# A change to a kernel

A Trainium2 kernel in Tile. Each change is traced through the code before it is run; then its result is given, and at the end why.

## The inputs

From the reference program:

~~~python
D_MODEL = 1024
BATCH = 1
SEQ = 512
DEPTH = 2
N_EVEN = (DEPTH + 1) // 2
N_ODD = DEPTH // 2
RMS_EPS = 1e-6
A_HEADS = 8
A_KV_HEADS = 2
A_HEAD_DIM = 64
A_WINDOW = 128
B_HEADS = 4
B_KEY_DIM = 64
B_VAL_DIM = 128
B_GATE_RANK = 16
B_GATE_TAU = 16.0
B_CHUNK = 64
C_HEADS = 8
C_HEAD_DIM = 128
C_BLOCK = 256
C_TOPK = 3
C_ROW_BLOCK = 128
REL_BUCKETS = 32
REL_MAX_DIST = 128
REL_HEADS = 8
MOE_GROUPS = 4
MOE_EXPERTS_PER_GROUP = 8
MOE_EXPERTS = MOE_GROUPS * MOE_EXPERTS_PER_GROUP
MOE_TOPK = 2
MOE_HIDDEN = 512
MOE_ROW_BLOCK = 128
EVEN_SPLITS = (A_HEADS * A_HEAD_DIM, A_KV_HEADS * A_HEAD_DIM, A_KV_HEADS * A_HEAD_DIM,
               B_HEADS * B_KEY_DIM, B_HEADS * B_KEY_DIM, B_HEADS * B_VAL_DIM,
               B_HEADS * B_VAL_DIM, B_GATE_RANK)
EVEN_IN = sum(EVEN_SPLITS)
EVEN_MIX = A_HEADS * A_HEAD_DIM + B_HEADS * B_VAL_DIM
ODD_MIX = C_HEADS * C_HEAD_DIM
kernel_name = 'hybrid_swa_gla_moba_hmoe_block'
_drawn_inputs = setup_inputs
def setup_inputs(seed: int = 0) -> dict:
    key = jax.random.key(seed)
    ks = iter(jax.random.split(key, 32))
    D = D_MODEL
    def nrm(shape, s):
        return jax.random.normal(next(ks), shape, jnp.float32) * s
    return {
        'x': nrm((BATCH, SEQ, D), 1.0),
        'c': nrm((BATCH, D), 1.0),
        'rel_bias': nrm((REL_BUCKETS, REL_HEADS), 0.5),
        'ada_w': nrm((DEPTH, D, 6 * D), 0.5 * D ** -0.5),
        'ada_b': nrm((DEPTH, 6 * D), 0.02),
        'norm1_w': 1.0 + nrm((DEPTH, D), 0.05),
        'norm2_w': 1.0 + nrm((DEPTH, D), 0.05),
        'even_w_in': nrm((N_EVEN, D, EVEN_IN), D ** -0.5),
        'even_w_out': nrm((N_EVEN, EVEN_MIX, D), EVEN_MIX ** -0.5),
        'a_q_norm': 1.0 + nrm((N_EVEN, A_HEAD_DIM), 0.05),
        'a_k_norm': 1.0 + nrm((N_EVEN, A_HEAD_DIM), 0.05),
        'a_sinks': nrm((N_EVEN, A_HEADS), 0.5),
        'b_gate_up': nrm((N_EVEN, B_GATE_RANK, B_HEADS * B_KEY_DIM), B_GATE_RANK ** -0.5),
        'b_gate_bias': nrm((N_EVEN, B_HEADS * B_KEY_DIM), 0.1),
        'b_out_norm': 1.0 + nrm((N_EVEN, B_VAL_DIM), 0.05),
        'odd_w_in': nrm((N_ODD, D, 3 * ODD_MIX), D ** -0.5),
        'odd_w_out': nrm((N_ODD, ODD_MIX, D), ODD_MIX ** -0.5),
        'c_q_norm': 1.0 + nrm((N_ODD, C_HEAD_DIM), 0.05),
        'c_k_norm': 1.0 + nrm((N_ODD, C_HEAD_DIM), 0.05),
        'moe_w_group': nrm((DEPTH, D, MOE_GROUPS), D ** -0.5),
        'moe_b_group': nrm((DEPTH, MOE_GROUPS), 0.01),
        'moe_w_expert': nrm((DEPTH, D, MOE_EXPERTS), D ** -0.5),
        'moe_b_expert': nrm((DEPTH, MOE_EXPERTS), 0.01),
        'moe_w1': nrm((DEPTH, MOE_EXPERTS, D, MOE_HIDDEN), D ** -0.5),
        'moe_w3': nrm((DEPTH, MOE_EXPERTS, D, MOE_HIDDEN), D ** -0.5),
        'moe_w2': nrm((DEPTH, MOE_EXPERTS, MOE_HIDDEN, D), MOE_HIDDEN ** -0.5),
    }
def setup_inputs(seed=0):
    import zlib
    import numpy as np
    out = dict(_drawn_inputs(seed))
    spreads = {}
    factors = {'a_q_norm': 8.0,
     'a_k_norm': 7.074,
     'a_sinks': 46.208,
     'b_gate_bias': 4.244,
     'b_out_norm': 4.119,
     'c_q_norm': 8.0,
     'c_k_norm': 8.0,
     'moe_b_group': 8.0,
     'moe_b_expert': 7.882}
    for name, (base, spread) in spreads.items():
        noise = np.random.default_rng([zlib.crc32(name.encode()), seed]).standard_normal(out[name].shape)
        drawn = base * np.exp(spread * noise) if base else spread * noise
        out[name] = jnp.asarray(drawn.astype(out[name].dtype))
    for name, factor in factors.items():
        out[name] = (out[name] * factor).astype(out[name].dtype)
    return out
~~~

## The kernel

This version passes the check below. Parts that the changes do not touch are left out, as marked.

~~~python
from contextlib import ExitStack
from collections import deque
import concourse.bass as bass
import concourse.tile as tile
from concourse import mybir
from concourse._compat import with_exitstack
F32 = mybir.dt.float32
F32R = mybir.dt.float32r
BF16 = mybir.dt.bfloat16
I32 = mybir.dt.int32
AF = mybir.ActivationFunctionType
OP = mybir.AluOpType
AX = mybir.AxisListType
DRAM = bass.MemoryType.DRAM
PSUM = bass.MemoryType.PSUM
P = 128
D = 1024
T = 512
KT = D // P
NT = T // P
E = 32
WIN = 64
HID = 512
NEG = -1.0e30
BIG = 4096.0
GSPLIT = 2
COMB_END = ((), (), (), (0, 2), (4, 6), (1, 3), (5, 7), ())
COMB = ((), (), (), (), (0, 2), (), (4, 6), ())
class Ring:
    def __init__(self, nc):
        self.nc = nc
        self.free = deque()
# ... lines 33 to 35 left out
    def add(self, tiles, kind):
        for t in tiles:
            self.free.append((t, kind))
        self.pump()
    def drop(self, kind):
        self.free = deque(f for f in self.free if f[1] != kind)
        assert all(v[1] != kind for v in self.loaded.values())
    def push(self, key, fill, kinds="AB"):
        self.pending.append((key, fill, kinds))
    def pump(self):
        while self.pending:
            key, fill, kinds = self.pending[0]
            slot = next((f for f in self.free if f[1] in kinds), None)
            if slot is None:
                return
            self.free.remove(slot)
            self.pending.popleft()
            fill(slot[0])
            self.loaded[key] = slot
    def get(self, key):
        self.pump()
        return self.loaded[key][0]
    def done(self, key):
        self.free.append(self.loaded.pop(key))
        self.pump()
@with_exitstack
def tile_hybrid_block(ctx, tc, a, out):
    nc = tc.nc
    V, S, G, PE, SP = nc.vector, nc.scalar, nc.gpsimd, nc.tensor, nc.sync
    def pool(stack, name, bufs=1, side="left", space=None):
        kw = dict(name=name, bufs=bufs)
        if space is not None:
# ... lines 68 to 77 left out
    ident, umat, slotrow, down32, below = cf[:, 0:128], cf[:, 128:256], cf[:, 256:384], cf[:, 384:416], cf[:, 416:544]
# ... lines 79 to 86 left out
    wr = cst.tile([P, KT, 36], F32, name="wr")
    br = cst.tile([P, 36], F32, name="br")
    def load_small():
        G.dma_start(sinkb, a["a_sinks"][0:1, :].broadcast_to([P, 8]))
        G.dma_start(farb, a["rel_bias"][31:32, :].broadcast_to([P, 8]))
    def load_router(l):
        S.dma_start(wr[:, :, 0:4], a["moe_w_group"][l].rearrange("(k p) g -> p k g", p=P))
        S.dma_start(wr[:, :, 4:36], a["moe_w_expert"][l].rearrange("(k p) g -> p k g", p=P))
        S.dma_start(br[:, 0:4], a["moe_b_group"][l:l + 1, :].broadcast_to([P, 4]))
        S.dma_start(br[:, 4:36], a["moe_b_expert"][l:l + 1, :].broadcast_to([P, 32]))
# ... lines 97 to 101 left out
    base = cst.tile([P, 1], F32, name="base")
# ... lines 103 to 107 left out
    ring, aring = Ring(nc), Ring(nc)
    NA, NC, NB = 3, 2, 10
    slots_c = []
    def q_ada_cols(j, c):
        def fill(t):
            SP.dma_start(t, a["ADAC"][4 * j + c])
        ring.push(("adac", j, c), fill, "CTA")
    ada = deque()
    def q_ada(l, j):
        for k in range(KT):
            def fill(t, k=k):
                SP.dma_start(t, a["ada_w"][l, 128 * k:128 * k + 128, 1024 * j:1024 * j + 1024])
            aring.push((l, j, k), fill, "C")
            ada.append((l, j, k))
    slot_of = {key: n for n, key in enumerate(_win_slots())}
    def q_cols(key, n):
        for i in range(KT * n // 2048):
            def fill(t, i=i):
                SP.dma_start(t, a["WIN"][slot_of[key, i]])
            yield (key, i), fill
    def q_wout(l):
        for i in range(4):
# ... lines 130 to 144 stand in the diff
    def plan():
        kvq = list(q_cols("kvq", 512))
        for c in range(4):
            for j in (1, 0):
                q_ada_cols(j, c)
            if c % 2 == 0:
                q_list([kvq[c // 2]])
# ... lines 152 to 164 stand in the diff
        v = sm.tile([P, n], F32, name=f"rv_{tag}")
        y = sm.tile([P, n], F32, name=f"ry_{tag}")
        t = sm.tile([P, n], F32, name=f"rt_{tag}")
        V.tensor_scalar(v, ss, inv, 1e-6, op0=OP.mult, op1=OP.add)
        S.activation(t, v, AF.Ln)
        S.activation(y, t, AF.Exp, scale=-0.5)
        V.scalar_tensor_tensor(t, y, -0.5, y, op0=OP.mult, op1=OP.mult)
        V.tensor_tensor(t, t, v, OP.mult)
        r = y if out is None else out
        V.scalar_tensor_tensor(r, t, 1.5, y, op0=OP.add, op1=OP.mult)
        return r
    acc_of, g1_of, ada_end = {}, [], deque()
# ... lines 177 to 179 left out
    def ada_cols(tmp, ps, condb, quart, j, c):
        key = ("adac", j, c)
        w = ring.get(key).rearrange("p (k c) -> p k c", k=8)
        acc = tmp.tile([P, 256], F32, name="adac", bufs=2)
# ... lines 184 to 195 left out
        ring.done(key)
# ... lines 197 to 203 left out
    def ada_finish(tmp, ps):
        while ada_end:
            lm, j = ada_end.popleft()
            acc, brow = acc_of[lm, j]
            if j in (2, 5):
                p = None
                for h in range(2):
                    hs = slice(512 * h, 512 * h + 512)
                    G.tensor_tensor(acc[0:1, hs], acc[0:1, hs], brow[h], OP.add)
# ... lines 213 to 234 left out
    def ada_step(tmp, ps, n=1):
        for _ in range(n):
# ... lines 237 to 240 left out
            w = aring.get(key)
            if k == 0:
                ada_finish(tmp, ps)
                rows = [tmp.tile([1, 512], F32, name="adarow", bufs=2) for _ in range(2 * (j in (2, 5)))]
                for h, row in enumerate(rows):
                    S.dma_start(row, a["ada_b"][lm:lm + 1, 1024 * j + 512 * h:1024 * j + 512 * h + 512])
                acc_of[lm, j] = tmp.tile([P, D], F32, name="adaacc"), rows
# ... lines 248 to 253 left out
            aring.done(key)
            if k == KT - 1:
                ada_end.append((lm, j))
        if not ada:
            ada_finish(tmp, ps)
# ... lines 259 to 263 left out
    for l in range(2):
        s1, s2 = "left", "right"
        with ExitStack() as att:
            hp = pool(att, f"hT{l}", side=s2)
            hTh = hp.tile([P, KT, T], F32R, name=f"hTh{l}")
            hTl = hp.tile([P, KT, T], F32R, name=f"hTl{l}")
            ppP = pool(att, f"ppP{l}", bufs=4, space=PSUM)
            ppA = pool(att, f"ppA{l}", bufs=4, space=PSUM)
            com = pool(att, f"com{l}", side=s2)
            sm = pool(att, f"sm{l}", bufs=4, side=s2)
            g1_of.append(com.tile([P, D], F32, name="g1"))
            def split_w(src):
                hi = com.tile([P, 512], F32R, name="whi", bufs=2)
                lo = com.tile([P, 512], F32R, name="wlo", bufs=2)
                S.copy(hi, src)
                G.tensor_tensor(lo, src, hi.bitcast(F32), OP.subtract)
                return hi, lo
            def tiles_first(first, high, low):
                for i in range(NT):
                    high(i, slice(128 * i, 128 * i + 128))
                    if not first:
                        low(i, slice(128 * i, 128 * i + 128))
                for i in range(NT * first):
                    low(i, slice(128 * i, 128 * i + 128))
            def proj_tok(key, n_ada):
                banks = [ppP.tile([P, 512], F32, name="pp") for _ in range(NT)]
                for k in range(KT):
                    hi, lo = split_w(ring.get((key, k // 4)).rearrange("p (k c) -> p k c", k=4)[:, k % 4, :])
# ... lines 292 to 296 left out
                    if k % 4 == 3:
                        ring.done((key, k // 4))
                return banks
            def proj_T(get, m, n_ada):
                bank = ppP.tile([P, 512], F32, name="pp")
                for q in range(2):
                    hi = com.tile([P, 4, 128], F32R, name="whi", bufs=2)
                    lo = com.tile([P, 4, 128], F32R, name="wlo", bufs=2)
                    src = get(q)
                    S.copy(hi[:, :, 0:m], src)
                    G.tensor_tensor(lo[:, :, 0:m], src, hi[:, :, 0:m].bitcast(F32), OP.subtract)
# ... lines 308 to 314 left out
            def head_norm(src, nh, hd, dst):
                sq = com.tile([P, 512], F32, name="sq", bufs=2)
                S.activation(sq[:, 0:nh * hd], src, AF.Square)
                st = sm.tile([P, nh], F32, name=f"st{nh}")
                V.tensor_reduce(st, sq[:, 0:nh * hd].rearrange("p (h d) -> p h d", h=nh), axis=AX.X, op=OP.add)
                r = rsqrt(sm, st, nh, 1.0 / hd, f"h{nh}")
                V.tensor_tensor(dst, src.rearrange("p (h d) -> p h d", h=nh),
                                r.unsqueeze(2).broadcast_to([P, nh, hd]), OP.mult)
# ... lines 323 to 326 left out
            if l == 0:
                per = pool(att, "per0", side=s1)
                oAh = per.tile([P, 4, T], F32R, name="oAh")
                oAl = per.tile([P, 4, T], F32R, name="oAl")
                vb = per.tile([P, NT, 512], F32, name="vb")
                kbT = per.tile([P, 2, T], F32, name="kbT")
                qbT = per.tile([P, 2, T], F32, name="qbT")
# ... lines 334 to 336 left out
            else:
                qkp = pool(att, "qk1", side=s2)
                per = pool(att, "per1", side=s1)
                qg1 = qkp.tile([P, 4, T], F32, name="qg1")
                kg1 = qkp.tile([P, 4, T], F32, name="kg1")
                oA = [per.tile([P, 4, T], F32R, name=f"o{n}") for n in ("Ah", "Al")]
                strip1 = per.tile([P, 4, 256], F32, name="strip1")
            with ExitStack() as ln:
                tmp = pool(ln, f"lnt{l}", side=s1)
                if l == 0:
                    rowsb = tmp.tile([45, P], F32, name="rowsb")
                    SP.dma_start(rowsb, a["ROWS"])
                    SP.dma_start(cf, a["CF"][:, 0:544])
                    condb = tmp.tile([P, KT, 32], F32, name="condb")
                    quart = tmp.tile([P, 1], F32, name="quart")
                    S.dma_start(quart, a["CF"][:, 544:545])
                    adabr = tmp.tile([96, P], F32, name="adabr")
                    for i in range(NT):
                        (SP, S)[i % 2].dma_start(x_t[:, i, :], a["x"][0, 128 * i:128 * i + 128, :])
                    SP.dma_start(adabr, a["ada_b"].rearrange("l (j p) -> (l j) p", p=P))
                    slots_c += [wA.tile([P, 2048], F32, name=f"wC{i}") for i in range(NC)]
                    slots_a = [wA.tile([P, 2048], F32, name=f"wA{i}") for i in range(NA)]
                    ring.add(slots_c, "C")
                    ring.add([tmp.tile([P, 2048], F32, name=f"wT{i}") for i in range(2)], "T")
                    ring.add(slots_a, "A")
                    relb = tmp.tile([33, 8], F32, name="relb")
                    V.memset(relb, 1.0)
                    G.dma_start(relb[0:32, :], a["rel_bias"])
                    G.dma_start(wab, a["WAB"])
# ... lines 366 to 370 left out
                    S.activation(e8, cols[:, 0:8], AF.Exp, scale=-1.0)
# ... lines 372 to 374 left out
                    V.tensor_copy(condb, cond.unsqueeze(2).broadcast_to([P, KT, 32]))
# ... lines 376 to 381 left out
                xn = tmp.tile([P, NT, D], F32, name="xn")
                for i in range(NT):
                    S.activation(xn[:, i, :], x_t[:, i, :], AF.Square, accum_out=ss[:, i:i + 1])
                with tc.high_priority():
                    r = rsqrt(sm, ss, NT, 1.0 / D, "ln")
                    for h in range(2):
                        hs = slice(512 * h, 512 * h + 512)
                        for i in range(NT):
                            if i % 2:
                                S.activation(xn[:, i, hs], x_t[:, i, hs], AF.Identity, scale=r[:, i:i + 1])
# ... lines 392 to 394 left out
                for k in range(KT):
                    if l == 0 and k % 2 == 0:
                        ada_cols(tmp, ppA, condb, quart, 1, k // 2)
                        ada_cols(tmp, ppA, condb, quart, 0, k // 2)
                    p = transpose_to(ppA, [xn[:, i, 128 * k:128 * k + 128] for i in range(NT)])
                    t = tmp.tile([P, T], F32, name="ht", bufs=2)
                    S.activation(hTh[:, k, :], p, AF.Identity, scale=sc[:, k:k + 1], bias=sh[:, k:k + 1])
                    if l == 0:
                        S.activation(t, p, AF.Identity, scale=sc[:, k:k + 1], bias=sh[:, k:k + 1])
                    else:
                        V.tensor_scalar(t, p, sc[:, k:k + 1], sh[:, k:k + 1], op0=OP.mult, op1=OP.add)
                    (G if k % 2 or l == 0 else V).tensor_tensor(hTl[:, k, :], t, hTh[:, k, :].bitcast(F32), OP.subtract)
                if l == 0:
                    for h in range(2):
                        hs = slice(384 * h, 384 * h + 384)
                        cb = com.tile([33, 512], F32, name="raw", bufs=2)
                        G.dma_start(cb[:, 0:384], a["CB"][:, hs])
# ... lines 412 to 417 left out
            if l == 0:
                load_router(0)
                ring.drop("C")
                ring.drop("T")
# ... lines 422 to 429 left out
            def out_a(c2, oh, ol):
                banks = [ppP.tile([P, 512], F32, name="pp") for _ in range(NT)]
                for k in range(4):
                    w = ring.get(("wo", l, k // 2)).rearrange("p (k c) -> p k c", k=2)[:, k % 2, :]
# ... lines 434 to 471 left out
            def norm2(tmp, i):
# ... lines 473 to 476 left out
                xT = []
# ... lines 478 to 491 left out
            if l == 0:
# ... lines 493 to 553 left out
                with ExitStack() as sw:
# ... lines 555 to 560 left out
                    def swa_a(g2, n):
# ... lines 562 to 581 left out
                        for kv in range(2):
                            for gg in range(2):
                                c4 = 2 * kv + gg
                                S.activation(lg[:, kv, gg, 0:nk], lg[:, kv, gg, 0:nk], AF.Exp,
                                             bias=m4[:, c4:c4 + 1], scale=1.0, accum_out=den[:, c4:c4 + 1])
# ... lines 587 to 597 left out
                    def swa_b(g2, n, lg):
                        nb = 1 if n == 0 else 2
                        pt = swp.tile([P, 2, 2, 256], F32, name="pt", bufs=2)
                        for gg in range(2):
                            p2 = transpose_to(ppA, [lg[:, kv, gg, 128 * b:128 * b + 128]
                                                    for kv in range(2) for b in range(nb)])
                            S.copy(pt[:, :, 0:nb, 128 * gg:128 * gg + 128],
                                   p2[:, 0:256 * nb].rearrange("p (v b q) -> p v b q", v=2, b=nb))
                        po = ppA.tile([P, 512], F32, name="pa")
                        for b in range(nb):
                            for kv in range(2):
                                PE.matmul(po[64 * kv:64 * kv + 64, 0:256],
                                          va[:, n - nb + 1 + b, 64 * kv:64 * kv + 64], pt[:, kv, b, :],
                                          start=(b == 0), stop=(b == nb - 1), skip_group_check=True)
                        hi = oAh[:, 2 * g2:2 * g2 + 2, 128 * n:128 * n + 128]
                        src = po[:, 0:256].rearrange("p (g q) -> p g q", g=2)
                        S.copy(hi, src)
                        V.tensor_tensor(oAl[:, 2 * g2:2 * g2 + 2, 128 * n:128 * n + 128], src, hi.bitcast(F32),
                                        OP.subtract)
                    last = None
                    for n in range(NT):
                        for g2 in range(2):
                            lg = swa_a(g2, n)
                            if last is not None:
                                swa_b(*last)
                            ada_step(com, ppA, 2)
                            last = (g2, n, lg)
                    swa_b(*last)
# ... lines 626 to 628 left out
                srb = gp.tile([P, 4, T], F32, name="srb")
# ... lines 630 to 634 left out
                for c in range(7):
                    i, r0 = c // 2, 64 * (c % 2)
                    p = ppA.tile([P, 512], F32, name="pa")
                    for pr in range(2):
                        for hh in range(2):
                            PE.matmul(p[64 * hh:64 * hh + 64, 128 * pr:128 * pr + 128],
                                      kd[r0:r0 + 64, i, 128 * pr + 64 * hh:128 * pr + 64 * hh + 64],
                                      vb[r0:r0 + 64, i, 256 * pr + 128 * hh:256 * pr + 128 * hh + 128],
                                      start=True, stop=True, skip_group_check=True)
                    for pr in range(2):
                        V.scalar_tensor_tensor(st[:, c + 1, pr, :], st[:, c, pr, :], dec[:, pr, c:c + 1],
                                               p[:, 128 * pr:128 * pr + 128], op0=OP.mult, op1=OP.add)
                for hh in range(4):
                    def get(q, hh=hh):
                        return ring.get(("rb", q)).rearrange("p (k c) -> p k c", k=4)[:, :, 128 * hh:128 * hh + 128]
                    b = proj_T(get, 128, 0)
                    s1t = com.tile([P, 512], F32, name="sq", bufs=2)
                    S.activation(s1t, b, AF.Exp, scale=-1.0)
                    S.activation(s1t, s1t, AF.Ln, bias=1.0, scale=1.0)
                    S.activation(s1t, s1t, AF.Exp, scale=-1.0)
                    V.scalar_tensor_tensor(srb[:, hh, :], b, cols[:, 42:43], s1t, op0=OP.mult, op1=OP.mult)
                for q in range(2):
                    ring.done(("rb", q))
                op_ = pool(glo, "oTB", side=s2)
                oBh = op_.tile([P, 4, T], F32R, name="oBh")
                oBl = op_.tile([P, 4, T], F32R, name="oBl")
                at_of, stg_of = {}, {}
                def gla_a(i):
                    ts = slice(128 * i, 128 * i + 128)
                    at = at_of[i] = gp.tile([P, 4, 128], F32, name="at", bufs=2)
                    pa2 = [ppA.tile([P, 512], F32, name="pa") for _ in range(2)]
                    for hh in range(4):
                        pr, od = hh // 2, hh % 2
                        PE.matmul(pa2[od][:, 128 * pr:128 * pr + 128], kbT[64 * od:64 * od + 64, pr, ts],
                                  qbT[64 * od:64 * od + 64, pr, ts], start=True, stop=True)
                    for od in range(2):
                        V.tensor_tensor(at[:, od::2, :], pa2[od][:, 0:256].rearrange("p (h q) -> p h q", h=2),
                                        umat.unsqueeze(1).broadcast_to([P, 2, 128]), OP.mult)
                def gla_b(i):
                    at = at_of.pop(i)
                    stg = stg_of[i] = com.tile([P, 4, 128], F32, name="stg", bufs=2)
                    for od in range(2):
                        po = ppA.tile([P, 512], F32, name="pa")
                        for pr in range(2):
                            hh, hs = 2 * pr + od, slice(128 * pr, 128 * pr + 128)
                            PE.matmul(po[:, hs], at[:, hh, :], vb[:, i, 128 * hh:128 * hh + 128],
                                      start=True, stop=False, skip_group_check=True)
                            for r in range(2):
# ... lines 683 to 685 left out
                                PE.matmul(po[64 * r:64 * r + 64, hs],
                                          qbT[64 * od:64 * od + 64, pr, 64 * c:64 * c + 64],
                                          st[64 * od:64 * od + 64, c, pr, :], start=False, stop=True,
                                          skip_group_check=True)
                        head_norm(po[:, 0:256], 2, 128, stg[:, od::2, :])
                def gla_c(i):
# ... lines 692 to 694 left out
                    ob = com.tile([P, 4, 128], F32, name="sq", bufs=2)
                    V.tensor_tensor(ob, p.rearrange("p (h t) -> p h t", h=4), srb[:, :, ts], OP.mult)
                    S.copy(oBh[:, :, ts], ob)
                    V.tensor_tensor(oBl[:, :, ts], ob, oBh[:, :, ts].bitcast(F32), OP.subtract)
# ... lines 699 to 729 left out
            else:
# ... lines 731 to 733 left out
                qg = [g0p.tile([P, 4, T], F32, name="qg0"), qg1]
                kg = [g0p.tile([P, 4, T], F32, name="kg0"), kg1]
# ... lines 736 to 758 left out
                def unit_a(g, i, hh):
# ... lines 760 to 765 left out
                    if nf:
                        m0 = sm.tile([P, 1], F32, name="m0")
                        V.tensor_tensor_reduce(lg[:, 0:nf], p[:, 0:nf], farb[:, h:h + 1].broadcast_to([P, nf]), 1.0,
# ... lines 769 to 773 left out
                    S.activation(lg[:, 0:nk], lg[:, 0:nk], AF.Exp, bias=m1, scale=1.0, accum_out=dn)
# ... lines 775 to 777 left out
                def unit_b(g, i, hh, lg):
# ... lines 779 to 782 left out
                    po = ppA.tile([P, 512], F32, name="pa")
                    for j in range(i + 1):
                        PE.matmul(po[:, 0:128], vts[g][:, j, 128 * hh:128 * hh + 128], pt[:, 128 * j:128 * j + 128],
                                  start=(j == 0), stop=(j == i))
                    ts = slice(128 * i, 128 * i + 128)
                    oh, ol = oT[g]
                    S.copy(oh[:, hh, ts], po[:, 0:128])
                    V.tensor_tensor(ol[:, hh, ts], po[:, 0:128], oh[:, hh, ts].bitcast(F32), OP.subtract)
                def units(g, i):
                    last = None
                    for hh in range(4):
                        lg = unit_a(g, i, hh)
                        if last is not None:
                            unit_b(*last)
                        last = (g, i, hh, lg)
                    unit_b(*last)
# ... lines 799 to 814 left out
                oB = [g1p.tile([P, 4, T], F32R, name=f"o{n}") for n in ("Bh", "Bl")]
# ... lines 816 to 831 left out
                out_b(1, *oB)
                out_b(0, *oB)
                norm2(l2t, 1)
                norm2(l2t, 0)
                l2s.close()
        aring.drop("C")
        ring.add(slots_c, "C")
        moe = ctx.enter_context(ExitStack())
        h2p = pool(moe, f"h2{l}", side=s2)
        h2h = h2p.tile([P, NT, D], F32R, name=f"h2h{l}")
        h2l = h2p.tile([P, NT, D], F32R, name=f"h2l{l}")
        wB = pool(moe, f"wB{l}", side=s1)
# ... lines 844 to 852 stand in the diff
            def rtile(shape, name, dt=F32):
                return rp.tile([P] + shape, dt, name=name)
            def bc(ap, n):
                return ap.unsqueeze(2).broadcast_to([P, NT, n])
            pw = ps.tile([P, 512], F32, name="busy", bufs=1)
            for _ in range(5):
                tc.keep_in_program_order(PE.matmul(pw, ones, cf[:, 0:512], start=True, stop=True))
            for i in tiles:
                S.activation(h2h[:, i, :], x_t[:, i, :], AF.Identity, scale=r2[:, i:i + 1])
                if i != tiles[3]:
                    t = rp.tile([P, D], F32, name="hx", bufs=2)
                    S.activation(t, x_t[:, i, :], AF.Identity, scale=r2[:, i:i + 1])
                    G.tensor_tensor(h2l[:, i, :], t, h2h[:, i, :].bitcast(F32), OP.subtract)
            def first_max(src, m, w, f, g):
                t, n = src.shape[1], src.shape[2]
                m, w, f = m[:, g], w[:, g, :], f[:, g]
                wide = [P, t, n]
                V.tensor_reduce(m, src, axis=AX.X, op=OP.max)
                V.tensor_tensor(w, src, m.unsqueeze(2).broadcast_to(wide), OP.is_equal)
                V.tensor_tensor(w, w, down32[:, 0:n].unsqueeze(1).broadcast_to(wide), OP.mult)
                V.tensor_reduce(f, w, axis=AX.X, op=OP.max)
                V.tensor_tensor(w, w, f.unsqueeze(2).broadcast_to(wide), OP.is_equal)
# ... lines 875 to 877 left out
            ml, mk1, mk2 = (rtile([NT, E], n) for n in ("ml", "mk1", "mk2"))
            mkb = rtile([NT, E], "mkb", BF16)
            for g in ((slice(0, 3), slice(3, 4)), (slice(1, 4), slice(0, 1)))[l]:
# ... lines 881 to 883 left out
                V.tensor_tensor(ml[:, g, :].rearrange("p t (g e) -> p t g e", g=4),
                                lgt[:, g, 4:36].rearrange("p t (g e) -> p t g e", g=4),
                                goh[:, g, :].unsqueeze(3).broadcast_to([P, nt, 4, 8]), OP.add)
                first_max(ml[:, g, :], v1, mk1, fst, g)
                V.scalar_tensor_tensor(ml[:, g, :], mk1[:, g, :], 2 * NEG, ml[:, g, :], op0=OP.mult, op1=OP.add)
                first_max(ml[:, g, :], v2, mk2, fst, g)
                V.tensor_tensor(mkb[:, g, :], mk1[:, g, :], mk2[:, g, :], OP.add)
            pr_ = ps.tile([P, NT, E], F32, name="prk")
            for i in range(NT):
                for i2_ in range(i + 1):
                    PE.matmul(pr_[:, i, :], trib if i2_ == i else onesb, mkb[:, i2_, :], start=(i2_ == 0), stop=(i2_ == i))
            pc = ps.tile([P, E], F32, name="pcn")
            for i in range(NT):
# ... lines 897 to 904 stand in the diff
            pg = rtile([NT], "pg")
            V.tensor_reduce(pg, ge, axis=AX.X, op=OP.add)
            V.reciprocal(pg, pg)
            ex = rtile([NT], "ex")
            tc.keep_in_program_order(V.tensor_tensor(ex, v2, v1, OP.subtract))
            S.activation(ex, ex, AF.Exp)
            g_1 = rtile([NT], "g_1")
            V.tensor_scalar(g_1, ex, 1.0, None, op0=OP.add)
            V.reciprocal(g_1, g_1)
# ... lines 914 to 922 stand in the diff
        def select(rdx, m, tag):
            sel = (mu if tag else mt).tile([P, NT, m], F32R, name=f"sel{tag}")
            ne = m // WIN
            V.tensor_tensor(sel.rearrange("p i (e s) -> p i e s", e=ne),
                            slotrow[:, 0:m].rearrange("p (e s) -> p e s", e=ne).unsqueeze(1).broadcast_to([P, NT, ne, WIN]),
                            rdx.unsqueeze(3).broadcast_to([P, NT, ne, WIN]), OP.is_equal)
            return sel
        def gather(sel, m, h, psn):
            cs = slice(512 * h, 512 * h + 512)
            p = ps.tile([P, 512], F32, name=psn, bufs=1)
            for i in range(NT):
                PE.matmul(p[0:m], sel[:, i, :], h2h[:, i, cs], start=(i == 0), stop=False)
                PE.matmul(p[0:m], sel[:, i, :], h2l[:, i, cs], start=False, stop=(i == NT - 1))
                yield p
        def modulate(dst, src, kk, eng):
            if eng is S:
                S.activation(dst, src, AF.Identity, scale=sc2[:, kk:kk + 1], bias=sh2[:, kk:kk + 1])
            else:
                V.tensor_scalar(dst, src, sc2[:, kk:kk + 1], sh2[:, kk:kk + 1], op0=OP.mult, op1=OP.add)
        def flip_rows(xg, xT, q):
            p = ps.tile([P, 512], F32, name="tr", bufs=2)
            for k in range(4):
                PE.transpose(p[:, 128 * k:128 * k + 128], xg[:, 512 * q + 128 * k:512 * q + 128 * k + 128], ident)
            for k in range(4):
                modulate(xT[:, 4 * q + k, :], p[:, 128 * k:128 * k + 128], 4 * q + k, (V, S)[k % 2])
        def flip_sel(sel, m, psn, nb, tag):
            p = ps.tile([P, 512], F32, name=psn, bufs=nb)
            for i in range(NT):
                PE.transpose(p[0:m, 128 * i:128 * i + 128], sel[:, i, :].bitcast(F32), ident)
            s2s = []
            for ee in range(m // WIN):
                t = (mu if tag else mt).tile([P, T], F32R, name=f"s2{tag}", bufs=1 if tag else 3)
                S.copy(t[0:64], p[64 * ee:64 * ee + 64])
# ... lines 956 to 963 stand in the diff
        def act(p, tag):
            gt = mu.tile([P, 256], F32, name=tag)
            S.activation(gt, p[:, 0:256], AF.Silu)
            V.tensor_tensor(gt, gt, p[:, 256:512], OP.mult)
            return gt
        def flip_hidden(gt, psn, nb):
            p = ps.tile([P, 512], F32, name=psn, bufs=nb)
            for c2 in range(2):
                PE.transpose(p[:, 128 * c2:128 * c2 + 128], gt[:, 128 * c2:128 * c2 + 128], ident)
            gT = mu.tile([P, 2, 128], F32, name="gT")
            S.copy(gT, p[:, 0:256].rearrange("p (c s) -> p c s", c=2))
# ... lines 975 to 986 stand in the diff
                              skip_group_check=True)
            yt = mu.tile([P, 512], F32, name="ytm")
            V.tensor_tensor(yt, py, g2r, OP.mult)
            y2 = new_y2() if y2 is None else y2
            for h in range(2):
                hs, ls = slice(64 * h, 64 * h + 64), slice(64 - 64 * h, 128 - 64 * h)
# ... lines 993 to 1008 stand in the diff
        def prep_a(pr):
            sel = select(rd[:, :, 2 * pr:2 * pr + 2], 128, "")
            part[pr] = sel
        def prep_x(pr):
# ... lines 1013 to 1021 stand in the diff
                for p in gather(sel, WIN, h, psn):
                    pass
                eng(xgo[64 * h:64 * h + 64], p[0:64])
            xTo = xg[:, 512:1024].rearrange("p (k s) -> p k s", k=KT)
            p = ps.tile([P, 512], F32, name="cmb", bufs=2)
            for k in range(4):
                PE.transpose(p[:, 128 * k:128 * k + 128], xgo[:, 128 * k:128 * k + 128], ident)
            for h in range(2):
                for k in range(4):
# ... lines 1031 to 1050 stand in the diff
            sel = part[0]
            for h in range(2):
                hs = slice(512 * h, 512 * h + 512)
                i = tiles[3]
                V.scalar_tensor_tensor(h2l[:, i, hs], x_t[:, i, hs], r2[:, i:i + 1], h2h[:, i, hs].bitcast(F32),
                                       op0=OP.mult, op1=OP.subtract)
                for p in gather(sel, 128, h, ("gat", "ov")[h]):
                    pass
                S.copy(xg[:, hs], p)
# ... lines 1060 to 1088 stand in the diff
                    it = gather(sel, 128, odd, "gat")
                    for _ in range(GSPLIT):
                        next(it)
                    gT = flip_hidden(gt, "tr", 2)
                    for pg in it:
                        pass
                    if odd:
                        S.copy(xg[:, 512:1024], pg)
                        prep_x(pr + 1)
                        for q in range(2):
                            between[q + 1].append(lambda q=q: flip_rows(xg, ready[pr + 1][0], q))
                    else:
# ... lines 1101 to 1113 stand in the diff
                combine(*pend, j, *(("cmb", 2), ("tr", 2))[j // 2 % 2], tmp={2: "xg", 5: "ytm"}.get(j))
                if l == 1:
                    i, hs = j // 2, slice(512 * (j % 2), 512 * (j % 2) + 512)
                    SP.dma_start(out[0, 128 * i:128 * i + 128, hs], x_t[:, i, hs])
        ring.drop("B")
        ring.drop("C")
        moe.close()
def _consts():
    import math
    import numpy as np
    f = np.float32
    i = np.arange(128)
# ... lines 1126 to 1164 left out
def _weights(inputs):
# ... lines 1166 to 1174 left out
    w1, w3 = (v[n].reshape(2, E, 4, 2, P, HID) for n in ("moe_w1", "moe_w3"))
    w13 = np.empty((2, E, 4, P, 2, 2, HID), np.float32)
    w13[:, :, :, :, :, 0] = w1.transpose(0, 1, 2, 4, 3, 5)
    w13[:, :, :, :, :, 1] = w3.transpose(0, 1, 2, 4, 3, 5)
    w2 = np.ascontiguousarray(v["moe_w2"].reshape(2, E, 2, 2, P, D).transpose(0, 1, 2, 4, 3, 5))
    wab = np.ascontiguousarray(w_in[0][:, 2304:2320].reshape(KT, P, 16).transpose(1, 0, 2))
    return {"WIN": win, "ADAC": adac, "WOUT": wout, "W13": w13.reshape(2, E, 4, P, 2048),
            "W2": w2.reshape(2, E, 2, P, 2048), "WAB": wab}
_INS = ['x', 'rel_bias', 'ada_w', 'ada_b', 'a_sinks', 'b_gate_up', 'b_gate_bias', 'moe_w_group', 'moe_b_group',
        'moe_w_expert', 'moe_b_expert']
def kernel(**inputs):
# ... lines 1186 to 1194 left out
    for name, v in host.items():
        arrays[f"in_{name}"] = v
        aps[name] = nc.dram_tensor(f"in_{name}", v.shape, mybir.dt.from_np(v.dtype), kind="ExternalInput").ap()
    o = nc.dram_tensor("out_0", (1, T, D), F32, kind="ExternalOutput").ap()
# ... lines 1199 to 1202 left out
~~~

## The check

Each version is built for the chip and then run in the instruction-level simulator with its race detector on. The run must end, and the outputs must be finite and agree with the reference within bounds. A version can fail by a data race, a semaphore race, a deadlock, NaN or inf, wrong values, a read of memory that it has not written, or a refusal by the build. The simulator fills memory that was never written with NaN and refuses most reads of bytes that still belong to an earlier tile. Tile gives a tile its slot at its first write; tiles of one tag take their slots in the order in which the code first writes them, while other ready work may be reordered; a deadlock over slots is found when the kernel is built.

## Change 1, to the kernel above

~~~diff
--- before.py
+++ after.py
@@ -130,15 +130,18 @@
             def fill(t, i=i):
                 SP.dma_start(t, a["WOUT"][l, i])
             ring.push(("wo", l, i), fill, "A")
+    extra_of = {}
+    def load_w(t, l, e, i):
+        if isinstance(e, int):
+            SP.dma_start(t, (a["W13"][l, e, i] if i < 4 else a["W2"][l, e, i - 4]))
+        else:
+            w = a["W13"][l, bass.ds(e, 1), i] if i < 4 else a["W2"][l, bass.ds(e, 1), i - 4]
+            SP.dma_start(t, w.rearrange("e p c -> (e p) c"))
     def q_expert(l, e):
-        for i in range(4):
+        for i in range(6):
             def fill(t, i=i):
-                SP.dma_start(t, a["W13"][l, e, i])
-            ring.push(("w13", l, e, i), fill, "ABC")
-        for i in range(2):
-            def fill(t, i=i):
-                SP.dma_start(t, a["W2"][l, e, i])
-            ring.push(("w2", l, e, i), fill, "ABC")
+                load_w(t, l, e if e < E else extra_of[l], i)
+            ring.push(("w", l, e, i), fill, "ABC")
     def q_list(items):
         for it in items:
             ring.push(it[0], it[1], "A")
@@ -152,13 +155,13 @@
         for key, n in (("kb", 256), ("qa", 512), ("vb", 512), ("rb", 512)):
             q_list(q_cols(key, n))
         q_wout(0)
-        for e in range(E):
+        for e in range(E + 1):
             q_expert(0, e)
         for g in range(2):
             for j in range(3):
                 q_list(q_cols(("o", j, g), 512))
         q_wout(1)
-        for e in range(E):
+        for e in range(E + 1):
             q_expert(1, e)
     plan()
     def rsqrt(sm, ss, n, inv, tag, out=None):
@@ -844,9 +847,11 @@
         ring.add([wB.tile([P, 2048], F32, name=f"wB{l}_{i}") for i in range(NB)], "B")
         tiles = ((0, 1, 2, 3), (3, 2, 1, 0))[l]
         mk_ = pool(moe, f"mk{l}", side=s1)
-        rd = mk_.tile([P, NT, E], F32, name="rd")
-        gd = mk_.tile([P, NT, E], F32, name="gd")
-        cnt = mk_.tile([1, E], I32, name="cnt")
+        rd = mk_.tile([P, NT, E + 2], F32, name="rd")
+        gd = mk_.tile([P, NT, E + 1], F32, name="gd")
+        cnt = mk_.tile([P, E], F32, name="cnt")
+        code = wr.rearrange("p k e -> p (k e)")[:, 0:7 * E].rearrange("p (w e) -> p w e", w=7)
+        pick = mk_.tile([1, 2], I32, name="pick")
         with ExitStack() as rt:
             rp = pool(rt, f"rt{l}", side=s1)
             ps = pool(rt, f"rtp{l}", bufs=2, space=PSUM)
@@ -897,8 +902,8 @@
                 PE.matmul(pc, onesb, mkb[:, i, :], start=(i == 0), stop=(i == NT - 1))
             md = rtile([NT, E], "md")
             V.tensor_scalar(md, mkb, BIG, -BIG, op0=OP.mult, op1=OP.add)
-            V.tensor_tensor(rd, pr_, md, OP.add)
-            V.tensor_copy(cnt, pc[0:1, :])
+            V.tensor_tensor(rd[:, :, 0:E], pr_, md, OP.add)
+            V.tensor_copy(cnt, pc)
             ge = rtile([NT, 4], "ge")
             tc.keep_in_program_order(V.tensor_tensor(ge, gl_, bc(gm, 4), OP.subtract))
             S.activation(ge, ge, AF.Exp)
@@ -914,9 +919,9 @@
             V.tensor_tensor(g_1, g_1, pg, OP.mult)
             g_2 = rtile([NT], "g_2")
             V.tensor_tensor(g_2, g_1, ex, OP.mult)
-            V.tensor_tensor(gd, mk1, bc(g_1, E), OP.mult)
+            V.tensor_tensor(gd[:, :, 0:E], mk1, bc(g_1, E), OP.mult)
             V.tensor_tensor(mk2, mk2, bc(g_2, E), OP.mult)
-            V.tensor_tensor(gd, gd, mk2, OP.add)
+            V.tensor_tensor(gd[:, :, 0:E], gd[:, :, 0:E], mk2, OP.add)
         ps = pool(moe, f"mps{l}", bufs=1, space=PSUM)
         mt = pool(moe, f"mt{l}", side=s2)
         mu = pool(moe, f"mu{l}", side=s2)
@@ -956,8 +961,8 @@
                 V.tensor_copy(t[64:128], p[64 * ee:64 * ee + 64])
                 s2s.append(t)
             return s2s
-        def stage1_k(e, p, xT, off, k):
-            w = ring.get(("w13", l, e, k // 2)).rearrange("p (k m c) -> p k m c", k=2, m=2)
+        def stage1_k(wt, p, xT, off, k):
+            w = wt(k // 2).rearrange("p (k m c) -> p k m c", k=2, m=2)
             for h in range(2):
                 PE.matmul(p[64 * h:64 * h + 64, :], xT[:, k, off:off + 64], w[:, k % 2, :, 256 * h:256 * h + 256],
                           start=(k == 0), stop=(k == KT - 1), skip_group_check=True)
@@ -975,12 +980,12 @@
             return gT
         def new_y2():
             return [mu.tile([P, 512], F32R, name="y2", bufs=3) for _ in range(2)]
-        def stage2(e, gT, psn, between={}, low=(G, V), y2=None):
+        def stage2(wt, gT, psn, between={}, low=(G, V), y2=None):
             py = ps.tile([P, 512], F32, name=psn, bufs=1)
             for kt in range(4):
                 for do in between.get(kt, ()):
                     do()
-                w = ring.get(("w2", l, e, kt // 2)).rearrange("p (k c) -> p k c", k=2)
+                w = wt(4 + kt // 2).rearrange("p (k c) -> p k c", k=2)
                 for h in range(2):
                     PE.matmul(py[64 * h:64 * h + 64, :], gT[:, kt % 2, 64 * (kt // 2):64 * (kt // 2) + 64],
                               w[:, kt % 2, 512 * h:512 * h + 512], start=(kt == 0), stop=(kt == 3),
@@ -993,16 +998,16 @@
                 S.copy(y2[h][hs], yt[hs])
                 low[h].tensor_tensor(y2[h][ls], yt[hs], y2[h][hs].bitcast(F32), OP.subtract)
             return y2
-        def combine(e, s2, y2, j, psn, nb, tmp=None):
+        def combine(gate, s2, y2, j, psn, nb, tmp=None):
             i, h = j // 2, j % 2
             p = ps.tile([P, 512], F32, name=psn, bufs=nb)
             PE.matmul(p, s2[:, 128 * i:128 * i + 128], y2[h], start=True, stop=True)
             xs = x_t[:, i, 512 * h:512 * h + 512]
             if tmp is None:
-                V.scalar_tensor_tensor(xs, p, gd[:, i, e:e + 1], xs, op0=OP.mult, op1=OP.add)
+                V.scalar_tensor_tensor(xs, p, gate(i), xs, op0=OP.mult, op1=OP.add)
             else:
                 t = xg[:, 512:1024] if tmp == "xg" else mu.tile([P, 512], F32, name=tmp)
-                S.activation(t, p, AF.Identity, scale=gd[:, i, e:e + 1])
+                S.activation(t, p, AF.Identity, scale=gate(i))
                 G.tensor_tensor(xs, xs, t, OP.add)
         ready, part = {}, {}
         xg = mt.tile([P, D], F32, name="xg")
@@ -1013,9 +1018,41 @@
             ready[pr] = [mt.tile([P, KT, 128], F32, name="xT"), None]
         def prep_s(pr):
             ready[pr][1] = flip_sel(part[pr], 128, "tr", 2, "")
-        def window(e, first, y2o):
-            rdw = mu.tile([P, NT], F32, name="rdw")
-            V.tensor_scalar(rdw, rd[:, :, e], first, None, op0=OP.subtract)
+        def find_windows():
+            for w in range(7):
+                V.tensor_scalar(code[:, w, :], cnt, float(WIN * (w + 1)), None, op0=OP.is_gt)
+                V.scalar_tensor_tensor(code[:, w, :], down32, float(32 * (6 - w)), code[:, w, :], op0=OP.add, op1=OP.mult)
+        def next_window(rdw, gw):
+            m, d = (mu.tile([P, 1], F32, name=n) for n in ("wm", "wd"))
+            t3 = mu.tile([P, 256], F32, name="gto")[:, 0:7 * E].rearrange("p (w e) -> p w e", w=7)
+            oh = mu.tile([P, E], F32, name="woh")
+            cf_ = code.rearrange("p w e -> p (w e)")
+            V.tensor_reduce(m, cf_, axis=AX.X, op=OP.max)
+            V.scalar_tensor_tensor(t3.rearrange("p w e -> p (w e)"), cf_, m, cf_, op0=OP.is_equal, op1=OP.mult)
+            V.tensor_reduce(oh, t3.rearrange("p w e -> p e w"), axis=AX.X, op=OP.max)
+            V.tensor_scalar(oh, oh, 0.0, None, op0=OP.is_gt)
+            V.scalar_tensor_tensor(cf_, cf_, m, cf_, op0=OP.is_lt, op1=OP.mult)
+            ob = oh.unsqueeze(1).broadcast_to([P, NT, E])
+            t4 = t3.rearrange("p w e -> p (w e)")[:, 0:NT * E].rearrange("p (t e) -> p t e", t=NT)
+            for src, dst in ((gd, gw), (rd, rdw)):
+                V.tensor_tensor(t4, src[:, :, 0:E], ob, OP.mult)
+                V.tensor_reduce(dst, t4, axis=AX.X, op=OP.add)
+            V.tensor_tensor(t4[:, 0, :], oh, down32, OP.mult)
+            V.tensor_reduce(d, t4[:, 0, :], axis=AX.X, op=OP.add)
+            V.tensor_tensor(m, m, d, OP.subtract)
+            V.tensor_scalar(m, m, 2.0, -7.0 * WIN, op0=OP.mult, op1=OP.add)
+            V.tensor_scalar(rdw, rdw, m, None, op0=OP.add)
+            V.tensor_scalar(d, d, -1.0, 32.0, op0=OP.mult, op1=OP.add)
+            V.tensor_scalar(d, d, 31.0, None, op0=OP.min)
+            V.tensor_copy(pick[:, 0:1], d[0:1, :])
+        def window():
+            rdw, gw = (mu.tile([P, NT], F32, name=n) for n in ("rdw", "gw"))
+            next_window(rdw, gw)
+            ev = nc.values_load(pick[0:1, 0:1], engines=(mybir.EngineType.SP,), min_val=0, max_val=E - 1)
+            for i in range(6):
+                load_w(spare[i], l, ev, i)
+            wt = lambda i: spare[i]
+            y2o = new_y2()
             sel = select(rdw.unsqueeze(2), WIN, "o")
             xgo = mu.tile([P, 512], F32, name="ytm")
             for h, (psn, eng) in enumerate((("ov", V.tensor_copy), ("py", S.copy))):
@@ -1031,20 +1068,13 @@
                     modulate(xTo[:, 4 * h + k, :], p[:, 128 * k + 64 * h:128 * k + 64 * h + 64], 4 * h + k, (V, S)[k % 2])
             po = ps.tile([P, 512], F32, name="ov", bufs=1)
             for k in range(KT):
-                stage1_k(e, po, xTo, 0, k)
+                stage1_k(wt, po, xTo, 0, k)
             gto = act(po, "gto")
             s2o = flip_sel(sel, WIN, "cmb", 2, "o")[0]
-            stage2(e, flip_hidden(gto, "py", 1), "py", low=(V, V), y2=y2o)
+            stage2(wt, flip_hidden(gto, "py", 1), "py", low=(V, V), y2=y2o)
             for n, j in enumerate((0, 2, 4, 6, 1, 3, 5, 7)):
-                combine(e, s2o, y2o, j, *(("cmb", 2), ("cmb", 2), ("ov", 1))[n % 3], tmp={4: "xg", 3: "ytm"}.get(j))
-        def overflow(e, cv):
-            y2o = new_y2()
-            window(e, float(WIN), y2o)
-            with tc.If(cv > 2 * WIN):
-                V.memset(base, 2.0 * WIN)
-                with tc.For_i(2, (cv + (WIN - 1)) // WIN):
-                    window(e, base, y2o)
-                    V.tensor_scalar(base, base, float(WIN), None, op0=OP.add)
+                combine(lambda i: gw[:, i:i + 1], s2o, y2o, j, *(("cmb", 2), ("cmb", 2), ("ov", 1))[n % 3],
+                        tmp={4: "xg", 3: "ytm"}.get(j))
         with tc.manual_schedule():
             prep_a(0)
             prep_x(0)
@@ -1060,29 +1090,37 @@
             for h in range(2):
                 flip_rows(xg, ready[0][0], h)
             pend = None
-            for e in range(E):
+            for e in range(E + 1):
                 pr, odd = e // 2, e % 2
                 xT, s2s = ready[pr]
-                more = 2 * pr + 2 < E
+                more, last = 2 * pr + 2 <= E, e == E
+                wt = lambda i, e=e: ring.get(("w", l, e, i))
                 if more and not odd:
                     prep_a(pr + 1)
                 p = ps.tile([P, 512], F32, name="h13", bufs=1)
                 for k in range(KT):
-                    stage1_k(e, p, xT, 64 * odd, k)
+                    stage1_k(wt, p, xT, 64 * odd, k)
                     if pend is not None:
-                        for j in (COMB if more or not odd else COMB_END)[k]:
+                        for j in (COMB_END if last else COMB)[k]:
                             combine(*pend, j, "cmb", 2)
                 gt = act(p, "gt")
                 if e == 0:
                     prep_s(0)
                     s2s = ready[0][1]
-                cv = nc.values_load(cnt[0:1, e:e + 1], min_val=0, max_val=T)
-                with tc.If(cv > WIN):
-                    overflow(e, cv)
+                if e == 2:
+                    find_windows()
+                    n_win = mu.tile([P, 1], F32, name="n_win")
+                    t3 = mu.tile([P, 256], F32, name="gto")[:, 0:7 * E].rearrange("p (w e) -> p w e", w=7)
+                    V.tensor_scalar(t3, code, 0.0, None, op0=OP.is_gt)
+                    V.tensor_reduce(n_win, t3.rearrange("p w e -> p (w e)"), axis=AX.X, op=OP.add)
+                    V.tensor_copy(pick[:, 1:2], n_win[0:1, :])
+                    V.memset(rd[:, :, E + 1], -BIG)
+                    next_window(rd[:, :, E], gd[:, :, E])
+                    extra_of[l] = nc.values_load(pick[0:1, 0:1], engines=(mybir.EngineType.SP,), min_val=0, max_val=E - 1)
                 for i in range(4):
-                    ring.done(("w13", l, e, i))
+                    ring.done(("w", l, e, i))
                 between = {1: [], 2: [], 3: []}
-                if pend is not None and (more or not odd):
+                if pend is not None and not last:
                     between = {kt: [lambda j=j, pd=pend: combine(*pd, j, "cmb", 2) for j in ((), (1, 3), (), (5, 7))[kt]] for kt in (1, 2, 3)}
                 if more:
                     sel = part[pr + 1]
@@ -1101,13 +1139,18 @@
                         V.tensor_copy(xg[:, 0:512], pg)
                 else:
                     gT = flip_hidden(gt, "tr", 2)
-                y2 = stage2(e, gT, "py", between, (G, V) if more or not odd else (V, V))
+                y2 = stage2(wt, gT, "py", between, (V, V) if last else (G, V))
                 if more and odd:
                     prep_s(pr + 1)
                     part.pop(pr + 1)
-                for i in range(2):
-                    ring.done(("w2", l, e, i))
-                pend = (e, s2s[odd], y2)
+                for i in range(4, 6):
+                    ring.done(("w", l, e, i))
+                pend = (lambda i, e=e: gd[:, i, e:e + 1], s2s[odd], y2)
+            nv = nc.values_load(pick[0:1, 1:2], min_val=0, max_val=15)
+            spare = [t for t, kind in ring.free if kind == "B"][:6]
+            with tc.If(nv > 1):
+                with tc.For_i(1, nv):
+                    window()
             if l == 0:
                 S.preload_act_table_set("natural_log_exp_and_others")
             for j in range(8):
~~~

### Trace

1. Hunks in order.
- `load_w`, `q_expert`: one key family `("w", l, e, i)`, i = 0..5. Expert 32 loads through `bass.ds(extra_of[l], 1)` on SP.
- `plan`: 33 experts per layer, 198 ring entries.
- `rd` becomes [P,4,34] and `gd` [P,4,33]. `cnt` becomes F32 [P,32]. `code` is a view of `wr` (224 of 288 columns). `pick` is I32 [1,2].
- Writes to `rd`, `gd` are limited to `0:E`. `cnt` copies all partitions of `pc`.
- `stage1_k`, `stage2`, `combine` take callables.
- `find_windows` and `next_window` are new, and `window` is rewritten. `overflow` is removed with its `If`, its `For_i` and its use of `base`.
- The loop runs to e = 32. Set-up is done at e == 2, and the per-expert `values_load`/`If` is removed.
- After the loop: `nv` (max 15), `spare`, `If(nv > 1)`, `For_i(1, nv)`.

2. Does the window code decode correctly? `first_max` takes the first maximum through the largest `down32`, which fits down32[e] = 32 − e. The constant lines are left out.
- Then code[w,e] = (32 − e + 32(6 − w)) · [cnt > 64(w+1)], in 1..224 and unique.
- In `next_window`, d = 32 − e, and m − d = 32(6 − w).
- `2.0, -7.0 * WIN` gives 384 − 64w − 448 = −64(w+1). For w = 0 the shift is −64, the old `float(WIN)`. For w = 6 it is −448.
- `d·(−1) + 32` gives e.
- The `is_lt` line removes only the maximum. Decoding holds.

3. What happens with no window (all `code` 0)? Then m = 0, `oh` = 0, gw = 0, rdw = 0 − 448, and d = 32, clamped to 31 by `OP.min`. No slot 0..63 equals −448, so `sel` is zero. Expert 31's weights act on the bias-only rows, and the result is scaled by gate 0. The values stay finite.

4. Is `extra_of[l]` set before the ring fills expert 32? The ring holds 3 A + 3 C + 10 B = 16 slots, and `pump` is FIFO.
- Entry (32, 0) is number 192 of the layer and is filled after about 176 `done` calls, near e = 29. The set-up at e = 2 comes well before that.
- For layer 0, the following entries are `"A"` only.
- Layer 1's expert 32 is filled inside layer 1's own loop, so no KeyError arises.

5. Are columns 32 and 33 written before they are read?
- `prep_a(16)` runs at e = 30 (`more`: 32 ≤ 32, even) and reads `rd[:, :, 32:34]`. Column 32 is written by `next_window(rd[:, :, E], ...)` and column 33 by `V.memset(..., -BIG)`, both at e = 2.
- `gd[:, :, 32]` comes from the same call and is first read in the final combines.
- `t4` reads only `src[:, :, 0:E]`, written by the router.
- `pick[:, 1:2]` is written before `nv` is loaded, and `pick[:, 0:1]` before each load of it.

6. Loop ends.
- e = 31: `more` is true and odd, so it gathers half 1 of pair 16, then `prep_x(16)`, `flip_rows` and `prep_s(16)`. It takes `COMB` (0,2,4,6) plus `between` (1,3,5,7) for expert 30.
- e = 32: 34 ≤ 32 is false, and `last` is true. `COMB_END` covers all eight j of expert 31, `between` is empty, and `s2s[0]` with offset 0 is used.
- After the loop, expert 32's eight combines follow the `If`. Each pend is combined exactly once.

7. Does `code` clobber live router weights?
- `wr` is read by the router matmuls that produce `lgt`. `find_windows` needs `cnt`, which descends from them, and Tile tracks the shared tile.
- The line that calls `load_router(1)` is left out. If it stood before layer 0's MoE loop, layer 1's router would be damaged.
- It cannot precede layer 0's router, which reads `wr` in `norm2`. No call is printed inside the MoE section, so it most plausibly stands in layer 1's attention part. It is then written after layer 0's last use of `code`.

8. Slots held across the `If`, tag `y2` (bufs = 3, two tiles per `new_y2`).
- At the `If`, pend holds both `y2` tiles of expert 32. Their readers are the eight combines after the block.
- One slot is free. Expert 31's tiles were released by `COMB_END`.
- `window()` now calls `y2o = new_y2()` inside the body and writes both tiles: h = 0 writes `y2[0]`, h = 1 writes `y2[1]`.
- That makes 2 + 2 = 4 live tiles on 3 slots.

9. Does the removed code give a counter-example?
- Before, `If(cv > WIN)` stood after `act(p, "gt")`. At that point `COMB` had run only j = 0,2,4,6, all with h = 0. So pend's `y2[0]` was finished and only `y2[1]` was live: 1 + 2 = 3, which fits.
- With `COMB_END` all of pend was finished.
- The constant bufs = 3 therefore matches the old placement and not the new one.
- In the new code `y2o[1]` gets its slot at its first write, `S.copy(y2[1][hs], yt[hs])`, and needs the release of one of expert 32's tiles or of `y2o[0]`.
- `y2o[0]` is read by combines written after that write. These are j = 0,2,4,6 and do not need `y2o[1]`, so its slot could free inside the body if reordering is allowed.
- But h = 0 runs `low[0]` on `y2[0]` and h = 1 the copy to `y2[1]`. With ready work reordered, the combines for h = 0 could finish first and release `y2o[0]`.

10. Can that escape be taken?
- The block sits under `tc.manual_schedule()`, as the added lines are indented inside it. On ScalarE, `S.copy(y2[1][hs], ...)` precedes in code the combine j = 4 with `tmp="xg"`, whose `S.activation(t, p, ...)` reads the product of `y2o[0]`. On VectorE, `low[1]` precedes the combines' `scalar_tensor_tensor`.
- The Trainium skill, "PSUM — Partial Sum Buffer", states that ScalarE and VectorE queues are strict FIFO.
- The matmuls reading `y2o[0]` use banks `cmb`, `cmb`, `ov`, then `cmb` for j = 6 (n = 3). That fourth one needs a `cmb` slot freed by VectorE's combine for j = 0.
- In code order that VectorE op is behind `low[1].tensor_tensor(y2[1][ls], ...)`, which waits for the slot. The cycle is then closed: slot → fourth matmul → `cmb` release → VectorE → slot.
- Expert 32's readers lie outside the `If`, which is scheduled as one unit, so they cannot help.

11. Remaining places.
- `spare` needs six free B slots. In layer 1 all ten are free at the end. In layer 0 the next pending entries take `"A"` only, so all ten are free too.
- Tag `s2o` is separate from `s2`. Tags `gto`, `wm`, `wd`, `woh` are released in sequence, and `xg` is free after e = 31.
- All new VectorE operands are SBUF from partition 0, and the pointer scalars are F32.
- Windows total at most 1024/64 − 1 = 15, so `max_val=15` holds.
- SBUF growth is a few hundred bytes per partition.

12. Weighing. The values, indices and first writes close. The slot count does not: four live `y2` tiles meet three slots inside a block that the final combines cannot enter. The one escape needs reordering that the manual schedule appears to exclude. That shortage is independent of data and would be found at build. Below it rank the unseen `load_router(1)` placement and the builder's handling of an SP register kept from e = 2 to e = 30. The forecast is a deadlock over slots.

Verdict before the run: it deadlocks (chance of passing: 22 in 100).

### Result

The version deadlocked.

~~~text
DeadlockException: Deadlock detected!
Tile y2_6151 (needed by I-6099, BassTileConditionalBlock from kernel.py::1151) is waiting for a slot of tag 'y2' (without tag= or offset=, a tile's tag is its name) of pool 'mu0' (bufs=3); only 2 of that tag's slots are held (by y2_6077, y2_6078), but this control-flow block can't start until as many are free as its body uses.
If the tiles on a line above must be live at the same time, raise bufs= for their tag or give some of them another tag.
  line 1242, in kernel: with tile.TileContext(nc) as tc:
~~~

## Trying a fix

Step 8 found this fault: `y2_6077` and `y2_6078` are expert 32's pair, leaving one slot where the block waits for `y2_6151` and its partner. Moving expert 32's eight combines before the `If` frees both without more SBUF; the output stores stay after the windows.

~~~diff
--- before.py
+++ after.py
@@ -1147,4 +1147,6 @@
                     ring.done(("w", l, e, i))
                 pend = (lambda i, e=e: gd[:, i, e:e + 1], s2s[odd], y2)
+            for j in range(8):
+                combine(*pend, j, *(("cmb", 2), ("tr", 2))[j // 2 % 2], tmp={2: "xg", 5: "ytm"}.get(j))
             nv = nc.values_load(pick[0:1, 1:2], min_val=0, max_val=15)
             spare = [t for t, kind in ring.free if kind == "B"][:6]
@@ -1155,5 +1157,4 @@
                 S.preload_act_table_set("natural_log_exp_and_others")
             for j in range(8):
-                combine(*pend, j, *(("cmb", 2), ("tr", 2))[j // 2 % 2], tmp={2: "xg", 5: "ytm"}.get(j))
                 if l == 1:
                     i, hs = j // 2, slice(512 * (j % 2), 512 * (j % 2) + 512)
~~~

At the `If` no `y2` tile remains live, so the body's two fit in three slots. The combines only add into `x_t`, so their order against the windows changes rounding alone, and layer 1 still stores after both. No tile is added. Risks are faults that the deadlock hid: the left-out `load_router(1)` against `code`, and the SP register kept until expert 32's loads. These weigh less than the closed count. Chance of passing: 77 in 100.

The patched version passed the check.

The run confirms that the block can start once expert 32's combines precede it, and that the left-out `load_router(1)` and the SP register did no harm in this check. It does not show whether `window()` executed, and the patched version was not run on a chip. The patch cures the fault and keeps the change whole. It gives up the chance for layer 1's output stores to overlap the final combines. The message's remedy of a larger `bufs=` for `y2` was not tried.

## Why change 1 failed

The rule comes from the message: a control-flow block cannot start until as many slots of a tag are free as its body uses. Under the manual schedule, a tile written before the block and read after it keeps its slot throughout. The old `If` also reached `new_y2()`, but stood after `act(p, "gt")`, where `COMB` or `COMB_END` had already used up `pend`'s first tile, so two slots could be freed.

On a chip. The build stops while the instructions are being ordered, so no program exists and nothing reaches a chip.

The trace in hindsight. The forecast was right, and step 8 decided it.

Step 9 is false in "or of `y2o[0]`": the block needs two free slots before it starts, so a release inside the body cannot serve. Step 10's "The cycle is then closed" describes a cycle inside the body, while the reported stop is at entry. Step 12's "The one escape needs reordering" falls with it, since the entry rule shuts that escape whatever the order inside the body.

Step 4's "3 A + 3 C + 10 B = 16 slots" miscounts: `NA, NC, NB = 3, 2, 10` gives 15, which leaves its conclusion standing. Step 11's "All new VectorE operands are SBUF" misses `pc` in `V.tensor_copy(cnt, pc)`, a PSUM tile.

Steps 2 (`down32`) and 7 (`load_router(1)`) rested on left-out lines. The patched version keeps `code` on `wr` and the `extra_of` register, and its pass closes step 12's lower doubts for this check only.

To carry over. When a change adds or moves a `tc.If` or `tc.For_i` block, or changes which tiles its body uses or which are read after it, count for each tag the tiles that are written before the block, not used in its body and read after it, and check that `bufs` minus that count covers the slots of the tag that the body uses.
